# A change to a kernel

A Trainium2 kernel in raw Bass. Each change is traced through the code before it is run; then its result is given, and at the end why.

## The inputs

From the reference program:

~~~python
D_MODEL = 1024
BATCH = 1
SEQ = 256
DEPTH = 2
GRID_W = 64
CTX_LEN = 256
HEAD_DIM = 64
MIX_WIDTH = D_MODEL
FOURIER_GROUPS = 4
FOURIER_WIDTH = MIX_WIDTH // 4
FOURIER_GROUP_DIM = FOURIER_WIDTH // FOURIER_GROUPS
GQA_HEADS = (MIX_WIDTH // 2) // HEAD_DIM
GQA_KV_HEADS = GQA_HEADS // 4
NA_HEADS = (MIX_WIDTH // 4) // HEAD_DIM
NA_WIN_H = 8
NA_WIN_W = 16
Q_BLOCK = 128
ROPE_THETA = 10000.0
ROPE_PAIRS_PER_AXIS = HEAD_DIM // 4
D_FF = 256 * math.ceil(8 * D_MODEL / 3 / 256)
N_BRANCHES = 3
N_MOD = 9
EPS = 1e-6
GQA_Q_WIDTH = GQA_HEADS * HEAD_DIM
GQA_KV_WIDTH = GQA_KV_HEADS * HEAD_DIM
NA_WIDTH = NA_HEADS * HEAD_DIM
PROJ_SPLITS = tuple(int(v) for v in np.cumsum([FOURIER_WIDTH, GQA_Q_WIDTH, GQA_KV_WIDTH, GQA_KV_WIDTH, NA_WIDTH, NA_WIDTH, NA_WIDTH]))
IN_PROJ_WIDTH = PROJ_SPLITS[-1] + N_BRANCHES * D_MODEL
kernel_name = "hybrid_gated_mixer_dit_block"
_drawn_inputs = setup_inputs
def setup_inputs(seed: int = 0) -> dict:
    key = jax.random.key(seed)
    ks = jax.random.split(key, 24)
    f32 = jnp.float32
    L, D = DEPTH, D_MODEL
    def w(k, shape, fan_in, gain=1.0):
        return (gain * fan_in ** -0.5) * jax.random.normal(k, shape, f32)
    def g(k, shape):
        return 1.0 + 0.02 * jax.random.normal(k, shape, f32)
    return {
        "x": jax.random.normal(ks[0], (BATCH, SEQ, D), f32),
        "c": jax.random.normal(ks[1], (BATCH, D), f32),
        "ctx": jax.random.normal(ks[2], (BATCH, CTX_LEN, D), f32),
        "c_ctx": jax.random.normal(ks[3], (D,), f32),
        "mod_w": w(ks[4], (L, D, N_MOD * D), D, 0.5),
        "mod_b": 0.01 * jax.random.normal(ks[5], (L, N_MOD * D), f32),
        "norm_ffn1": g(ks[6], (L, D)),
        "ffn1_w_in": w(ks[7], (L, D, 2 * D_FF), D),
        "ffn1_w_out": w(ks[8], (L, D_FF, D), D_FF),
        "norm_mix": g(ks[9], (L, D)),
        "w_in": w(ks[10], (L, D, IN_PROJ_WIDTH), D),
        "q_norm": g(ks[11], (L, HEAD_DIM)),
        "k_norm": g(ks[12], (L, HEAD_DIM)),
        "na_rpb": 0.1 * jax.random.normal(ks[13], (L, NA_HEADS, 2 * NA_WIN_H - 1, 2 * NA_WIN_W - 1), f32),
        "w_fourier": w(ks[14], (L, FOURIER_WIDTH, D), FOURIER_WIDTH),
        "w_gqa_out": w(ks[15], (L, GQA_Q_WIDTH, D), GQA_Q_WIDTH),
        "w_na_out": w(ks[16], (L, NA_WIDTH, D), NA_WIDTH),
        "w_o": w(ks[17], (L, D, D), D),
        "norm_ffn2": g(ks[18], (L, D)),
        "ffn2_w_in": w(ks[19], (L, D, 2 * D_FF), D),
        "ffn2_w_out": w(ks[20], (L, D_FF, D), D_FF),
        "final_norm": g(ks[21], (D,)),
    }
def setup_inputs(seed=0):
    import zlib
    import numpy as np
    out = dict(_drawn_inputs(seed))
    spreads = {}
    factors = {'mod_b': 5.071,
     'norm_ffn1': 8.0,
     'norm_mix': 8.0,
     'q_norm': 8.0,
     'k_norm': 8.0,
     'na_rpb': 8.0,
     'norm_ffn2': 8.0,
     'final_norm': 2.756}
    for name, (base, spread) in spreads.items():
        noise = np.random.default_rng([zlib.crc32(name.encode()), seed]).standard_normal(out[name].shape)
        drawn = base * np.exp(spread * noise) if base else spread * noise
        out[name] = __import__('jax').numpy.asarray(drawn.astype(out[name].dtype))
    for name, factor in factors.items():
        out[name] = (out[name] * factor).astype(out[name].dtype)
    return out
~~~

## The kernel

This version passes the check below. Parts that the changes do not touch are left out, as marked.

~~~python
from contextlib import ExitStack
import numpy as np
import concourse.bass as bass
from concourse import mybir
F32 = mybir.dt.float32
F32R = mybir.dt.float32r
ALU = mybir.AluOpType
ACT = mybir.ActivationFunctionType
AX_X = mybir.AxisListType.X
P = 128
D = 1024
DC = D // P
SEQ = 256
CTX = 256
TOK = SEQ + CTX
# ... lines 16 to 58 left out
def build(nc, t, out):
# ... lines 60 to 88 left out
    def head_tokens(l, kind):
        return SEQ if l == DEPTH - 1 and kind in ("q", "nq", "f") else TOK
# ... lines 91 to 94 left out
    def late_tokens(l):
        return SEQ if l == DEPTH - 1 else TOK
    def norm_tokens(k):
        return TOK if k < 5 else SEQ
# ... lines 99 to 105 left out
    def wide_parts(s):
        first = N_START * MG + s * WIDE
        parts, at = [], 0
        while at < WIDE:
# ... lines 110 to 148 left out
    x = sb("x", [P, DC, TOK])
    u_hi = sb("u_hi", [P, DC, TOK], F32R)
    u_lo = sb("u_lo", [P, DC, TOK], F32R)
# ... lines 152 to 154 left out
    sq = sb("sq", [P, 2, TOK])
    ssq = sb("ssq", [P, TOK])
    root = sb("root", [P, TOK])
    rstd = sb("rstd", [P, TOK])
    tmp = sb("tmp", [P, 4, TOK])
# ... lines 160 to 171 left out
    eps_col = sb("eps_col", [P, 1])
# ... lines 173 to 175 left out
    rsum = sb("rsum", [P, 2, 2])
    rstd_col = sb("rstd_col", [P, 2 * TOK // P])
# ... lines 178 to 180 left out
    with ExitStack() as st:
        h_hi = place(st, "h_hi", [P, FH, TOK], F32R)
        h_lo = place(st, "h_lo", [P, FH, TOK], F32R)
        sg = place(st, "sg", [P, 2, TOK])
        hf = place(st, "hf", [P, 2, TOK])
        place(st, "pad_first", [P, DC * U_GAP])
        mod_w = place(st, "mod_w", [P, 2, WIDE])
    with ExitStack() as st:
        place(st, "pad_hidden", [P, 2 * FH * TOK])
        first_hi_f = place(st, "first_hi_f", [P, DC, SEQ + U_GAP], F32R)
        place(st, "pad_mod", [P, 2 * WIDE + DC * U_GAP])
        first_lo_f = place(st, "first_lo_f", [P, DC, SEQ + U_GAP], F32R)
    with ExitStack() as st:
        first_hi_m = place(st, "first_hi_m", [P, DC, SEQ + U_GAP], F32R)
        first_lo_m = place(st, "first_lo_m", [P, DC, SEQ + U_GAP], F32R)
    with ExitStack() as st:
        tok_rows = place(st, "tok_rows", [P, 2 * TT, D])
        mod_first = place(st, "mod_first", [P, N_START, DC, MG])
        vec_rows = place(st, "vec_rows", [V_ROWS, DEPTH, P])
    with ExitStack() as st:
        y_rows = place(st, "y_rows", [P, TT, D])
    with ExitStack() as st:
        cat_hi = place(st, "cat_hi", [P, DC, TOK], F32R)
        cat_lo = place(st, "cat_lo", [P, DC, TOK], F32R)
        with ExitStack() as st2:
            qk = place(st2, "qk", [P, 1 + GQA_CHUNKS, TOK])
            nqk = place(st2, "nqk", [P, 4, TOK])
            Vn = place(st2, "Vn", [P, 4, 3 * P])
            bias = place(st2, "bias", [P, TT, NA_HEADS, SEQ])
            with ExitStack() as st3:
                probs = place(st3, "probs", [P, 2, 2, TOK])
                pT = place(st3, "pT", [P, 2, 4, SEQ])
            with ExitStack() as st3:
                dft_tok = place(st3, "dft_tok", [P, 2, TT, SEQ])
                dft_chan = place(st3, "dft_chan", [P, 2 * P])
                fT = place(st3, "fT", [P, 2, TOK])
                Zs = place(st3, "Zs", [P, 2, 4, 2 * P])
        with ExitStack() as st2:
            mg_hi = place(st2, "mg_hi", [P, DC, TOK], F32R)
            mg_lo = place(st2, "mg_lo", [P, DC, TOK], F32R)
            sig = place(st2, "sig", [P, 3, TOK])
    rope_cs = tmp[:, 3, :].rearrange("p (a t) -> p a t", a=2)
    vT = tmp[:, 0:3, :]
    def wo_bank(m):
        return 6 if m == 1 else 2 + m % 2
    def first_sig(j, n):
        return (sq[:, 0, 0:n], sq[:, 1, 0:n], root[:, 0:n])[j]
    def y_cols(d):
        return tmp[:].rearrange("p a (b n) -> p (a b) n", n=SEQ)[:, d, :].rearrange("p a n -> p (a n)")
    def head_sq(c, n):
        return (sq[:, 0, 0:n], sq[:, 1, 0:n], tmp[:, 2, 0:n])[c % 3]
    bank = ctx.enter_context(nc.psum_tensor("bank", [P, 8, 512], F32))
    vec_bank = bank[:, 4, 0:DEPTH * V_ROWS].rearrange("p (l r) -> p l r", l=DEPTH)
# ... lines 234 to 240 stand in the diff
    early_loaded = [S(f"early_loaded{i}") for i in range(RING)]
    rows_loaded = [S(f"rows_loaded{i}") for i in range(2)]
    vec_loaded = S("vec_loaded")
    ident_loaded = S("ident_loaded")
    const_loaded = S("const_loaded")
    def wait(eng, s, value):
        if not (isinstance(value, int) and value <= 0):
            eng.wait_ge(s, value)
    def turns(eng, n, body, peel=False):
        lo = int(peel)
        for q in range(lo):
            body(q)
        if n - lo > 1:
            with eng.Fori(lo, n) as i:
                body(i)
        elif n - lo == 1:
            body(lo)
    def bodies(eng, n, body, mods, peel=False):
        if mods:
            for i in range(n):
                body(i)
        else:
            turns(eng, n, body, peel)
    def finished(ph, j, c, i=0, per=0):
        return ph.at(j, c, i, per)[1] + 1
    def ffn_step(l, f, half):
        return ((2 * l + f - 1) * 2 + half) * FH
    def out_step(l, f, half=0):
        return DC + l * 5 * DC + {1: half * DC, 0: 2 * DC, 2: (3 + half) * DC}[f]
    def x_count(k):
        l, w = divmod(k - 1, 3)
        return out_step(l, (1, 0, 2)[w], 0 if w == 1 else 1)
    def norm_of(l, f):
        return 3 * l + {1: 0, 0: 1, 2: 2}[f]
    def phase_of(k):
        l, w = divmod(k, 3)
        return phases[((l, 1, "in", 0), (l, "head"), (l, 2, "in", 0))[w]]
    def bodies_of_mods(l, f, part, half):
        parts = BG_PARTS.get((l, f), {})
        if (part, half) not in parts:
            return None
        names = list(parts)
        first = BG_BASE[l, f] + sum(parts[o] for o in names[:names.index((part, half))])
        lead = 1 if part == "in" and half == 0 and norm_of(l, f) else 0
        return {lead + q: first + q for q in range(parts[part, half])}
    def mods_done(l, f):
        return N_START + sum(BG_COUNT[k] for k in BG_COUNT if k <= (l, f)) // (DC // 2)
    def sums_before(k):
# ... lines 289 to 296 stand in the diff
    def first_x(k):
        if norm_tokens(k) == SEQ:
            return u_hi, u_lo
        return (first_hi_m, first_lo_m) if k % 3 == 2 else (first_hi_f, first_lo_f)
    def first_operand(k, v, cols=slice(0, SEQ)):
        if v:
            return u_hi[:, :, SEQ:TOK], u_lo[:, :, SEQ:TOK]
        return tuple(a[:, :, cols] for a in first_x(k))
    def folded_step(l, f, s):
        return norm_tokens(norm_of(l, f)) == SEQ and not (isinstance(s, int) and s == FH - 1)
    def folded_unit(l, f, half, i, c):
        return norm_tokens(norm_of(l, f)) == SEQ and not (half == 1 and isinstance(i, int) and i == DC // 2 - 1 and c == 1)
    def lo_half(n, hi_, lo_):
        return hi_[:, :, SEQ:TOK] if n == SEQ else lo_[:, :, 0:n]
    def u_lo_of(k):
        return lo_half(norm_tokens(k), u_hi, u_lo)
    def sums_of(at, b):
        return bank[:, at, SEQ * b:SEQ * b + SEQ]
    def first_half(k, u, v):
        return bank[:, first_bank(k) + u, 0:SEQ] if v == 0 else bank[:, 6 + u, 0:SEQ]
    block = ctx.enter_context(nc.Block())
    @block.sync
    def _(sp):
        sp.dma_start(ident[:], t["c_ident"]).then_inc(ident_loaded, 16)
        sp.dma_start(vec_rows[:], t["vec_rows"]).then_inc(vec_loaded, 16)
        for s in range(2):
            rows = (t["x"], t["ctx"])[s]
            sp.dma_start(tok_rows[:, TT * s:TT * s + TT, :], rows.rearrange("(a p) d -> p a d", p=P)).then_inc(rows_loaded[s], 16)
        def load(ph, srcs, j, c, i=0, per=0):
            slot, g, _ = ph.at(j, c, i, per)
            if isinstance(g, int) and RING <= g < 2 * RING:
                sp.wait_ge(S("w_lo_ready"), g + 1)
            else:
                wait(sp, S("w_lo_ready"), (g - RING + 1) * 2)
            for p0, p1, k0, k1, src in srcs:
                sp.dma_start(w_raw[p0:p1, slot, k0:k1, :], src).then_inc(w_loaded[slot], 16)
        def load_first(G):
            g = START_GROUPS[G]
            w = t["mod_w"][0].rearrange("(k p) c -> p k c", p=P)
            for kh in range(2):
                ks = slice(MK * kh, MK * kh + MK)
                sp.dma_start(mod_first[:, g, ks], w[:, ks, MG * g:MG * g + MG]).then_inc(first_loaded[2 * G + kh], 16)
        def load_early(part):
            ks = slice(LO_SPLIT * part, LO_SPLIT * part + LO_SPLIT)
            for q in range(RING):
                col = q % 2 * D_FF + q // 2 * P
                sp.dma_start(w_raw[:, q, ks, :], t["ffn1_w_in"][0].rearrange("(k p) c -> p k c", p=P)[:, ks, col:col + P])\
                  .then_inc(w_loaded[q] if part else early_loaded[q], 16)
# ... lines 345 to 350 left out
        for key in order:
# ... lines 352 to 385 left out
            elif key[1] == "gate":
# ... lines 387 to 390 left out
                def body(i):
                    for j in range(3):
                        load(ph, [(0, P, 0, DC, w[:, :, bass.ds(COL_GATE + j * D + i * P, P)])], j, 0, i, 1)
                    cols = bass.ds(i * P, P)
                    load(ph, [(HD, P, 2, 6, wg[1][:, :, cols]), (0, HD, 2, 6, wg[0][:, :, cols]),
                              (0, P, 0, 2, wf[:, :, cols]), (0, P, 6, 8, wn[:, :, cols])], 3, 0, i, 1)
# ... lines 397 to 410 left out
    def _(pool):
# ... lines 412 to 415 left out
        pool.memset(eps_col[:], EPS).then_inc(S("ones_set"), 1)
# ... lines 417 to 435 left out
                    if ph.g0 == 0 and isinstance(i, int) and i == 0:
                        lo_early(0)
                        lo_early(1)
                        return
                    for c in range(steps):
                        for j in range(2):
                            lo(ph, j, c, i, 2)
                if key[2] == "in":
                    turns(pool, FH // 2, body, peel=ph.g0 == 0)
                    body(FH // 2, 1)
                else:
                    turns(pool, DC // 2, body)
            elif key[1] == "head":
                for idx in range(len(HEAD)):
                    lo(ph, idx, 0)
            elif key[1] == "gate":
                turns(pool, DC, lambda i: [lo(ph, j, 0, i, 1) for j in range(4)])
            else:
                turns(pool, 2, lambda i: [lo(ph, j, c, i, 2) for c in range(2) for j in range(2)])
    @block.scalar
    def _(act):
        def hi(ph, j, c, i=0, per=0):
            slot, g, loaded = ph.at(j, c, i, per)
            n = ph.kd[j]
            act.wait_ge(w_loaded[slot], loaded)
            wait(act, S("w_used"), g - RING + 1)
            act.activation(w_hi[:, slot, 0:n, :], w_raw[:, slot, 0:n, :], ACT.Copy).then_inc(S("w_hi_ready"), 1)
        def hi_early(q, part):
            ks = slice(LO_SPLIT * part, LO_SPLIT * part + LO_SPLIT)
            act.wait_ge(w_loaded[q] if part else early_loaded[q], 16)
            act.activation(w_hi[:, q, ks, :], w_raw[:, q, ks, :], ACT.Copy)\
               .then_inc(S("w_hi_ready") if part else S("early_hi_ready"), 1)
        def first_hi(key):
            ph = phases[key]
            for q in range(2):
                hi(ph, q % ph.nu, q // ph.nu)
        def following(key):
            at = order.index(key) + 1
            return order[at] if at < len(order) else None
        def square_at(M, k, par, m, n):
            act.wait_ge(S("x_done"), M + 1)
            wait(act, S("ssq_added"), sums_before(k) + m - 1)
            act.activation(sq[:, par, 0:n], x[:, bass.ds(m, 1), 0:n].rearrange("p a n -> p (a n)"), ACT.Square).then_inc(S("sq_ready"), 1)
        def first_scaled(k, m, i=0):
            act.wait_ge(S("x_done"), x_count(k) + m + 1 + i * 2)
            for v in range(norm_tokens(k) // SEQ):
                cols = slice(SEQ * v, SEQ * v + SEQ)
                last = act.activation(first_operand(k, v)[0][:, bass.ds(m + i * 2, 1)].rearrange("p a n -> p (a n)"),
# ... lines 484 to 489 stand in the diff
            act.activation(root[:, 0:n], bank[:, 4, 0:n], ACT.Sqrt, bias=eps_col[:, 0:1]).then_inc(S("root_ready"), 1)
        def norm(k, key=None):
            n = norm_tokens(k)
            if k:
                ph = phases[key]
                root_of(k)
                for q in (3,) if k % 3 == 2 else (2, 3):
                    hi(ph, q % ph.nu, q // ph.nu)
            for d in range(DC):
                if k == 0 and d == DC // 2:
                    copy_mod(2)
                    hi_early(0, 1)
                    hi_early(1, 1)
                    copy_mod(3)
                    load_mod(BG_BASE[0, 1])
                q = DC * k + d
                if k == 0 and d % (DC // 2) == 0:
                    act.wait_ge(S("start_shift"), 2 * d // DC + 1)
                act.wait_ge(S("t_ready"), q + 1)
                for v in range(n // SEQ):
                    if k and SEQ * v + SEQ == n:
                        if d < DC - 1:
                            act.wait_ge(S("first_used"), (DC - 1) * (k - 1) + d + 1)
                        else:
                            act.wait_ge(S("w_used"), finished(ph, 1 % ph.nu, 1 // ph.nu))
                    cols = slice(SEQ * v, SEQ * v + SEQ)
                    last = act.activation(u_hi[:, d, cols], scaled_chunk(k, d, v), ACT.Identity, bias=colB[:, k, v, d:d + 1])
                    if k == 0 and d == 0 and v == 0:
                        last.then_inc(S("u_hi_stream"), 1)
                last.then_inc(S("u_hi_done"), 1)
                if k == 0 and d < 3:
                    hi_early(d + 1, 0)
                if k == 0 and d == DC - 1:
                    hi_early(2, 1)
                    hi_early(3, 1)
                if k and n == SEQ and d == DC - 3:
                    hi(ph, 4 % ph.nu, 4 // ph.nu)
            if k:
                act.wait_ge(S("rstd_spread"), k + 1)
                act.activation(rstd[:, 0:n], bank[:, 5, 0:n], ACT.Copy).then_inc(S("rstd_copied"), 1)
                for q in (4, 5) if n == TOK else (5,):
                    hi(ph, q % ph.nu, q // ph.nu)
        def load_mod(G):
            act.wait_ge(S("mod_mm"), 2 * G)
            s, b = wide_of(G)
            for par in range(2):
                for at, l, col, n in wide_parts(s):
                    w = t["mod_w"][l].rearrange("(k p) c -> p k c", p=P)
# ... lines 538 to 542 left out
        def ffn(l, f):
            k = norm_of(l, f)
            n = norm_tokens(k)
            nxt = norm_of(l, f) + 1
            if (l, f) in BG_BASE and k:
                act.wait_ge(S("u_ready"), DC * k + 1)
                load_mod(BG_BASE[l, f])
            def next_mod(mods, i):
                if mods and i in mods and mods[i] + 1 < BG_BASE[l, f] + BG_COUNT[l, f]:
                    load_mod(mods[i] + 1)
            for half in (0, 1):
                key = (l, f, "in", half)
                ph = phases[key]
                mods = bodies_of_mods(l, f, "in", half)
                s0 = ffn_step(l, f, half)
                def silu(s, c, i=0):
                    if folded_step(l, f, s):
                        act.wait_ge(S("gate_added"), half * (FH - 1) + s)
                    else:
                        act.wait_ge(S("w_used"), finished(phases[l, f, "in", half], 1, c, i, 2))
                    b = (s0 + c) % 2
                    wait(act, S("h_prod"), s0 + s - 1)
                    gate = sums_of(6, b) if folded_step(l, f, s) else bank[:, 2 * b + 1, 0:n]
                    act.activation(sg[:, b, 0:n], gate, ACT.Silu).then_inc(S("silu_ready"), 1)
                def first_silu():
                    act.wait_ge(S("gate_scaled"), 2 * l + f - 1)
                    for v in range(n // SEQ):
                        cols = slice(SEQ * v, SEQ * v + SEQ)
                        last = act.activation(sg[:, s0 % 2, cols], sg[:, s0 % 2, cols], ACT.Silu, bias=shift_sum[:, 1, v:v + 1])
                    last.then_inc(S("silu_ready"), 1)
                def body(i):
                    start = half == 0 and isinstance(i, int) and i == 0
                    for c in range(2):
                        if start and c == 0:
                            if not k:
                                for j in range(2):
                                    hi(ph, j, 2)
                        elif not start:
                            for j in range(2):
                                hi(ph, j, c + 1, i, 2)
                        if c == 1:
                            next_mod(mods, i)
                        if start and c == 0 and k:
                            first_silu()
                        else:
                            silu(c + i * 2, c, i)
                bodies(act, FH // 2, body, mods, peel=half == 0)
                first_hi(following(key))
                silu(FH - 1, FH - 1)
                key = (l, f, "out", half)
# ... lines 593 to 598 stand in the diff
                        hi(ph, j, c)
                def body(i, tail=False):
                    for c in range(2):
                        if not (tail and c + ahead > 1):
                            for j in range(2):
                                hi(ph, j, c + ahead, i, 2)
                        if tail and c == 0 and following(key):
                            first_hi(following(key))
                        if c == 1:
                            next_mod(mods, i)
                        if half == 1:
                            square_at(m0 + c + i * 2, nxt, c, c + i * 2, norm_tokens(nxt))
                            if nxt < 6:
                                first_scaled(nxt, c, i)
                bodies(act, DC // 2 - 1, body, mods, peel=half == 1 and nxt == 1)
                body(DC // 2 - 1, tail=True)
        act.wait_ge(S("vec_ready"), 1)
        act.wait_ge(S("sil_cleared"), 1)
        act.activation(sil[:, :, 0:2].rearrange("p k v -> p v k"), vec[:, 0, V_C:V_C + 2 * DC].rearrange("p (v k) -> p v k", v=2),
                       ACT.Silu).then_inc(S("sil_ready"), 1)
        for a in range(2 * TT):
            act.wait_ge(rows_loaded[a // TT], 16)
            act.activation(u_lo[:, 2 * a:2 * a + 2, :].rearrange("p a n -> p (a n)"), tok_rows[:, a, :], ACT.Square,
                           accum_out=row_sq[:, a:a + 1]).then_inc(S("row_sq_done"), 1)
        act.wait_ge(S("ones_set"), 3)
        act.wait_ge(S("row_sq_done"), 2 * TT)
        act.activation(root[:, 0:2 * TT], row_sq[:], ACT.Sqrt, bias=eps_col[:, 0:1], scale=1.0 / D).then_inc(S("root_ready"), 1)
        for G in range(2):
            copy_mod(G)
        hi_early(0, 0)
        norm(0)
        for l in range(DEPTH):
            ffn(l, 1)
            wait(act, S("o_ready"), job0[l] // 2)
            act.wait_ge(S("mod_mm"), 2 * BG_BASE[l, 1] + 2 * BG_COUNT[l, 1])
            act.dma_start(dft_chan[:], t["c_dft_chan"]).then_inc(S("dft_loaded"), 16)
            act.dma_start(dft_tok[:], t["c_dft_tok"]).then_inc(S("dft_loaded"), 16)
            norm(norm_of(l, 0), (l, "head"))
            ph = phases[l, "head"]
            act.wait_ge(S("u_ready"), DC * (norm_of(l, 0) + 1))
            act.dma_start(rope_cs, t["c_rope"]).then_inc(S("rope_loaded"), 16)
            act.dma_start(bias[:], t["na_bias"][l]).then_inc(S("bias_loaded"), 16)
            def square_head(c):
                n = head_tokens(l, HEAD[QK[c]][0])
                act.wait_ge(S("qk_raw"), 5 * l + c + 1)
                act.activation(head_sq(c, n), qk[:, c, 0:n], ACT.Square).then_inc(S("qk_sq"), 1)
            def root_head(c):
                n = head_tokens(l, HEAD[QK[c]][0])
# ... lines 647 to 649 left out
                act.activation(root[:, 0:n], bank[:, 4, 0:n], ACT.Sqrt, bias=eps_col[:, 0:1]).then_inc(S("qk_root"), 1)
# ... lines 651 to 685 left out
            def exps(q):
                kind, c, up, s = js[q]
                J = job0[l] + q
                keys = TOK if s == 0 else CTX
                act.wait_ge(S("max_ready"), J + 1)
                wait(act, S("pt_ready"), J - 1)
                for b in range(TT):
                    last = act.activation(probs[:, J % 2, b, 0:keys], bank[:, 2 * (J % 2) + b, 0:keys], ACT.Exp,
                                          bias=smax[:, J % 2, b:b + 1], accum_out=rsum[:, J % 2, b:b + 1])
# ... lines 695 to 709 left out
                    copy_head(at, which[:, at - first, :], 7).then_inc(S("fill_copied"), 1)
                    hi_ahead(at + RING)
                elif kind == "gate":
                    n = late_tokens(l)
                    act.wait_ge(S("qk_normed"), 5 * (l + 1))
                    act.wait_ge(S("w_used"), finished(phases[l, "gate"], at, 0, 0, 1))
                    act.activation(first_sig(at, n), bank[:, 7, 0:n], ACT.Copy).then_inc(S("fill_copied"), 1)
                    if at < 2:
                        hi_ahead(len(HEAD) + at + RING)
                elif kind == "vt":
                    copy_vn(at)
            for p, (middle, before, after) in enumerate(between(l)):
                for up in (0, 1):
                    if p:
                        copy_pt(2 * p - 2 + up)
                for up in (0, 1):
                    if p < NP:
                        exps(2 * p + up)
                for u in before + after:
                    evict(u)
            key = (l, "gate")
            ph = phases[key]
            n = late_tokens(l)
            def gate(i, j):
                act.wait_ge(S("w_used"), finished(ph, j, 0, i, 1))
                wait(act, S("prod_done"), DC * l + i)
                act.activation(sig[:, j, 0:n], bank[:, j, 0:n], ACT.Sigmoid).then_inc(S("sig_ready"), 1)
            act.wait_ge(S("fill_copied"), 9 * (l + 1))
            for j in range(3):
                act.activation(first_sig(j, n), first_sig(j, n), ACT.Sigmoid).then_inc(S("sig_ready"), 1)
            def body(i, last=False):
                hi(ph, 2, 0, i, 1)
                gate(i, 0)
                hi(ph, 3, 0, i, 1)
                gate(i, 1)
                if not last:
                    hi(ph, 0, 1, i, 1)
                    gate(i, 2)
                    hi(ph, 1, 1, i, 1)
                else:
                    first_hi((l, "wo"))
                    gate(i, 2)
            with act.Fori(1, DC - 1) as i:
                body(i)
            body(DC - 1, last=True)
            key = (l, "wo")
            ph = phases[key]
            k = norm_of(l, 2)
# ... lines 758 to 768 stand in the diff
                norm(k + 1, (l + 1, 1, "in", 0))
        act.wait_ge(S("row_ms"), 1)
        act.activation(root[:, 0:TT], bank[:, 4, 0:TT], ACT.Sqrt, bias=eps_col[:, 0:1]).then_inc(S("root_ready"), 1)
        act.wait_ge(S("row_rstd"), 1)
        for a in range(TT):
            act.wait_ge(S("yt_first"), a + 1)
            act.activation(y_rows[:, a, 0:512], bank[:, 2 * a, :], ACT.Copy, scale=rstd[:, a:a + 1]).then_inc(S("y_rows_act"), 1)
    @block.vector
    def _(dve):
        chain = [0]
        def link(ins):
            chain[0] += 1
            ins.then_inc(S("dve_chain"), 1)
            dve.wait_ge(S("dve_chain"), chain[0])
        def columns_scale(k, d0=0, d1=DC):
            l, w = k // 3, k % 3
            a0, a1 = 3 * DC * w + DC + d0, 3 * DC * w + DC + d1
            both = lambda cols: cols.unsqueeze(1).to_broadcast([P, 2, d1 - d0])
            rows = vec if k else vec_bank
            gain = rows[:, l, V_N1 + DC * w + d0:V_N1 + DC * w + d1]
            link(dve.tensor_tensor(colA[:, k, :, d0:d1], modcol[:, l, :, a0:a1], both(rows[:, l, a0:a1]), ALU.add))
            link(dve.scalar_tensor_tensor(out=colA[:, k, :, d0:d1], in0=colA[:, k, :, d0:d1], scalar=1.0, in1=both(gain),
                                          op0=ALU.add, op1=ALU.mult))
        def columns_shift(k, d0=0, d1=DC):
            l, w = k // 3, k % 3
            b0, b1 = 3 * DC * w + d0, 3 * DC * w + d1
            rows = vec if k else vec_bank
            return dve.tensor_tensor(colB[:, k, :, d0:d1], modcol[:, l, :, b0:b1],
                                     rows[:, l, b0:b1].unsqueeze(1).to_broadcast([P, 2, d1 - d0]), ALU.add)
        def columns_norm(k):
            columns_shift(k)
            columns_scale(k)
            shift = colB[:, k].rearrange("p v d -> p d v")
            shift_hi, shift_lo = first_operand(k, 0, slice(SEQ, SEQ + 2))
            link(dve.tensor_copy(shift_hi, shift))
            dve.tensor_tensor(shift_lo, shift, shift_hi.bitcast(F32), ALU.subtract)\
               .then_inc(S("shift_ready"), 1)
        def columns_gate(k):
            l, w = k // 3, k % 3
            for v in range(2):
                o = 3 * DC * w + 2 * DC
                link(dve.tensor_tensor(colG[:, k, v, :], modcol[:, l, v, o:o + DC], vec[:, l, o:o + DC], ALU.add))
                if w != 1:
                    link(dve.tensor_scalar(colG[:, k, v, :], colG[:, k, v, :], 0.5, None, ALU.mult))
        def add_squares(k, m, par, n):
            if last_direct(k, m):
                return
# ... lines 816 to 818 left out
        def first_split(k, m, i=0):
            dve.wait_ge(S("first_hi_done"), DC * (k - 1) + m + 1 + i * 2)
            for v in range(norm_tokens(k) // SEQ):
# ... lines 822 to 826 left out
        def rstd_of(k):
            n = norm_tokens(k)
# ... lines 829 to 833 left out
        def scale(k, d, v):
            cols = slice(SEQ * v, SEQ * v + SEQ)
            return dve.scalar_tensor_tensor(out=scaled_chunk(k, d, v), in0=x[:, d, cols], scalar=colA[:, k, v, d:d + 1],
                                            in1=bank[:, 5, cols], op0=ALU.mult, op1=ALU.mult)
        def remainder(k, d, v):
            cols = slice(SEQ * v, SEQ * v + SEQ)
            return dve.scalar_tensor_tensor(out=u_lo_of(k)[:, d, cols], in0=scaled_chunk(k, d, v), scalar=colB[:, k, v, d:d + 1],
                                            in1=u_hi[:, d, cols].bitcast(F32), op0=ALU.add, op1=ALU.subtract)
        def start_norm():
            def scaled(d, vs=(0, 1)):
                if d >= DC // 2 + 1:
                    dve.wait_ge(S("u_ready"), d - 2)
                for v in vs:
                    last = scale(0, d, v)
                if vs[-1] == 1:
                    last.then_inc(S("t_ready"), 1)
            def left(d):
                for v in range(2):
                    if d == 0 and v == 0:
                        dve.wait_ge(S("u_hi_stream"), 1)
                    else:
                        dve.wait_ge(S("u_hi_done"), d + 1)
                    last = remainder(0, d, v)
                last.then_inc(S("u_ready"), 1)
            half = DC // 2
            dve.wait_ge(S("rstd_spread"), 1)
            start_scale(0)
            scaled(0)
            scaled(1)
            start_shift(0)
            scaled(2, (0,))
            left(0)
            scaled(2, (1,))
            scaled(3, (0,))
            left(1)
            scaled(3, (1,))
            left(2)
            left(3)
            start_scale(1)
            scaled(half)
            scaled(half + 1)
            start_shift(1)
            scaled(half + 2)
            for d in range(half, DC):
                left(d)
                if d == half:
                    scaled(DC - 1)
        def norm(k):
            n = norm_tokens(k)
            rstd_of(k)
            dve.wait_ge(S("rstd_spread"), k + 1)
            def scaled(d):
                if d >= 3:
                    dve.wait_ge(S("u_ready"), DC * k + d - 2)
                for v in range(n // SEQ):
# ... lines 889 to 898 stand in the diff
                last.then_inc(S("u_ready"), 1)
            dve.wait_ge(S("rstd_copied"), k)
            ph = phase_of(k)
            dve.wait_ge(S("w_used"), finished(ph, 1 % ph.nu, 1 // ph.nu))
            b = first_bank(k)
            link(dve.tensor_copy(shift_sum[:], bank[:, b:b + 2, SEQ:SEQ + 2]))
        def mod_extract(G, layer, group):
            dve.wait_ge(S("mod_turned"), G + 1)
            parts = bank[:, 7, :].rearrange("p (a j r) -> p r a j", a=MGC, j=4)[:, 0:2]
            dve.tensor_reduce(modcol[:, layer, :, bass.ds(group * MGC, MGC)], parts, AX_X, ALU.add).then_inc(S("mod_kept"), 1)
        def wide_extract(mods, i):
            if not (mods and i in mods and wide_of(mods[i])[1] == DC // 2 - 1):
                return
            G = mods[i]
            dve.wait_ge(S("mod_mm"), 2 * G + 2)
            link(dve.transpose(mod_part[:], bank[:, 6, :]))
            rows = mod_part[:].rearrange("p (a r) -> p r a", r=32)[:, 0:2]
            parts = wide_parts(wide_of(G)[0])
            for at, l, col, n in parts:
                last = dve.tensor_copy(modcol[:, l, :, col // P:(col + n) // P], rows[:, :, at // P:(at + n) // P])
                if at + n < WIDE:
                    link(last)
            last.then_inc(S("mod_kept"), 1)
        def add_halves(at, sums):
            return dve.tensor_reduce(sums, bank[:, at, :].rearrange("p (h n) -> p n h", h=2), AX_X, ALU.add)
        def update_halves(done, b, m, k, count):
            dve.wait_ge(S("w_used"), done)
            xs = x[:, bass.ds(m, 1), 0:SEQ].rearrange("p a n -> p (a n)")
            for h, added in ((0, "x_half_done"), (1, "x_done")):
                if h:
                    dve.wait_ge(S("x_half_done"), count)
                dve.scalar_tensor_tensor(out=xs, in0=bank[:, b, SEQ * h:SEQ * h + SEQ], scalar=colG[:, k, 0, bass.ds(m, 1)],
                                         in1=xs, op0=ALU.mult, op1=ALU.add).then_inc(S(added), 1)
        def update(done, b, m, k, n):
            dve.wait_ge(S("w_used"), done)
            for v in range(n // SEQ):
                cols = slice(SEQ * v, SEQ * v + SEQ)
                xs = x[:, bass.ds(m, 1), cols].rearrange("p a n -> p (a n)")
                last = dve.scalar_tensor_tensor(out=xs, in0=bank[:, b, cols], scalar=colG[:, k, v, bass.ds(m, 1)],
                                                in1=xs, op0=ALU.mult, op1=ALU.add)
            last.then_inc(S("x_done"), 1)
        def ffn(l, f):
            k = norm_of(l, f)
            n = norm_tokens(k)
            nxt = k + 1
            for half in (0, 1):
                s0 = ffn_step(l, f, half)
                mods = bodies_of_mods(l, f, "in", half)
# ... lines 947 to 964 left out
                def first_hidden():
                    b = s0 % 2
                    dve.wait_ge(S("w_used"), finished(phases[l, f, "in", 0], 1, 0))
                    for u, (dst, done) in ((1, (sg, "gate_scaled")), (0, (hf, "up_scaled"))):
                        for v in range(n // SEQ):
                            cols = slice(SEQ * v, SEQ * v + SEQ)
                            last = dve.tensor_tensor(dst[:, b, cols], first_half(k, u, v), rstd[:, cols], ALU.mult)
                        last.then_inc(S(done), 1)
                    dve.wait_ge(S("up_scaled"), 2 * l + f - 1)
                    dve.wait_ge(S("silu_ready"), s0 + 1)
                    for v in range(n // SEQ):
                        cols = slice(SEQ * v, SEQ * v + SEQ)
                        last = dve.scalar_tensor_tensor(out=hf[:, b, cols], in0=hf[:, b, cols], scalar=shift_sum[:, 0, v:v + 1],
                                                        in1=sg[:, b, cols], op0=ALU.add, op1=ALU.mult)
# ... lines 979 to 993 left out
                else:
                    if k < 5:
                        dve.wait_ge(S("mod_kept"), wide_done(nxt // 3, (nxt % 3 * 3 + 2) * D))
                        columns_norm(nxt)
                    link(dve.memset(ssq[:], 0.0))
                m0 = out_step(l, f, half)
                mods = bodies_of_mods(l, f, "out", half)
                def body(i):
                    for c in range(2):
                        done = finished(phases[l, f, "out", half], 1, c, i, 2)
                        if folded_unit(l, f, half, i, c):
                            update_halves(done, 4 + c, c + i * 2, k, half * DC + c + 1 + i * 2)
                        else:
                            update(done, 4 + c, c + i * 2, k, n)
                        if half == 1:
                            add_squares(nxt, c + i * 2, c, norm_tokens(nxt))
                            if nxt < 6:
                                first_split(nxt, c, i)
# ... lines 1012 to 1017 left out
                bodies(dve, DC // 2 - 1, body, mods, peel=half == 1 and nxt == 1)
# ... lines 1019 to 1040 left out
        for l in range(DEPTH):
# ... lines 1042 to 1044 left out
            def raw(c):
# ... lines 1046 to 1048 left out
                if c < 2:
                    for v in range(n // SEQ):
                        cols = slice(SEQ * v, SEQ * v + SEQ)
                        last = dve.tensor_tensor(qk[:, c, cols], first_half(k, idx, v), rstd[:, cols], ALU.mult)
                    link(last)
                    for v in range(n // SEQ):
                        cols = slice(SEQ * v, SEQ * v + SEQ)
                        last = dve.tensor_scalar(qk[:, c, cols], qk[:, c, cols], shift_sum[:, idx, v:v + 1], None, ALU.add)
# ... lines 1057 to 1059 left out
            def head_rows(c):
                n = head_tokens(l, HEAD[QK[c]][0])
                cols = 2 * n // P
                dve.wait_ge(S("qk_root"), 5 * l + c + 1)
                link(dve.reciprocal(rstd_col[:, 0:cols], root[:, 0:cols]))
                dve.tensor_copy(rstd[:, 0:n].rearrange("p (a d) -> p a d", d=HD), rstd_col[:, 0:cols].unsqueeze(2).to_broadcast([P, cols, HD]))\
# ... lines 1066 to 1078 left out
            def rope(c):
# ... lines 1080 to 1082 left out
                link(dve.tensor_tensor(ssq[:, SEQ:TOK], qk[:, c, 0:SEQ], rope_cs[:, 0, :], ALU.mult))
                dve.tensor_tensor(qk[:, c, 0:SEQ], ssq[:, SEQ:TOK], ssq[:, 0:SEQ], ALU.add).then_inc(S("qk_ready"), 1)
# ... lines 1085 to 1101 left out
            def maximum(q):
                kind, c, up, s = js[q]
                J = job0[l] + q
                keys = TOK if s == 0 else CTX
# ... lines 1106 to 1154 left out
            def normalise(q):
                kind, c, up, s = js[q]
                J = job0[l] + q
                keys = TOK if s == 0 else CTX
                dve.wait_ge(S("exp_done"), J + 1)
                link(dve.reciprocal(rrec[:, J % 2, :], rsum[:, J % 2, :]))
# ... lines 1161 to 1196 left out
            def body(i):
                def gated(j):
                    dve.wait_ge(S("sig_ready"), 3 * MG0 + j + 1 + i * 3)
                    gates = first_sig(j, n) if isinstance(i, int) and i == 0 else sig[:, j, 0:n]
                    return dve.tensor_tensor(tmp[:, j, 0:n], bank[:, 3 + j, 0:n], gates, ALU.mult)
# ... lines 1202 to 1206 left out
                dve.tensor_tensor(tmp[:, 3, 0:n], tmp[:, 0, 0:n], tmp[:, 1, 0:n], ALU.add).then_inc(S("sum_step"), 1)
# ... lines 1208 to 1211 left out
                dve.tensor_tensor(tmp[:, 3, 0:n], tmp[:, 3, 0:n], tmp[:, 2, 0:n], ALU.add).then_inc(S("sum_step"), 1)
                dve.wait_ge(S("sum_step"), 2 * MG0 + 2 + i * 2)
                ms = mg_hi[:, bass.ds(i, 1), 0:n].rearrange("p a n -> p (a n)")
                dve.tensor_copy(ms, tmp[:, 3, 0:n]).then_inc(S("mg_hi_done"), 1)
                dve.wait_ge(S("mg_hi_done"), MG0 + 1 + i)
                dve.tensor_tensor(mg_lo[:, bass.ds(i, 1), 0:n].rearrange("p a n -> p (a n)"), tmp[:, 3, 0:n],
# ... lines 1218 to 1223 left out
            for m in range(DC):
                update(finished(phases[l, "wo"], m % 2, m // 2), wo_bank(m), m, k, late_tokens(l))
                add_squares(k + 1, m, m % 2, norm_tokens(k + 1))
# ... lines 1227 to 1238 left out
    def _(pe):
# ... lines 1240 to 1264 left out
        def pair(ph, units, dsts, n, k, first=True):
# ... lines 1266 to 1273 left out
            for kk in range(DC):
# ... lines 1275 to 1280 left out
                for u, (s, d, nn) in enumerate(zip(slots, dsts, n)):
                    ends = kk == 0, kk == DC - 1
                    if not early and norm_tokens(k) == SEQ:
# ... lines 1284 to 1286 left out
                    else:
                        xh, xl = first_operand(k, 0, slice(0, SEQ + 2))
                        last = three_of(bank[:, d, 0:SEQ + 2], s, kk, xh[:, kk], xl[:, kk], *ends)
                        if nn == TOK:
# ... lines 1291 to 1294 left out
                if early:
                    if kk < DC - 1:
                        last.then_inc(S("first_used"), 1)
                    if kk == MEAN_AT[sum(n)]:
                        mean_square(k)
                    if kk == SPREAD_AT[sum(n)]:
# ... lines 1301 to 1332 left out
        def token_sums(k):
            direct = last_direct(k, DC - 1)
            pe.wait_ge(S("ssq_added"), sums_before(k + 1))
            for a in range(norm_tokens(k) // P):
# ... lines 1337 to 1344 left out
        def spread(k):
            n = norm_tokens(k)
# ... lines 1347 to 1374 left out
        def ffn(l, f):
            k = norm_of(l, f)
            n = norm_tokens(k)
            for half in (0, 1):
# ... lines 1379 to 1405 left out
                m0 = out_step(l, f, half)
# ... lines 1407 to 1454 left out
        for l in range(DEPTH):
# ... lines 1456 to 1576 left out
            def scores(p):
                kind, c, _, s = js[2 * p]
                keys = slice(0, TOK) if s == 0 else slice(SEQ, TOK)
                nk = TOK if s == 0 else CTX
# ... lines 1581 to 1702 left out
            m0 = out_step(l, 0)
# ... lines 1704 to 1752 left out
    both = np.stack([np.cos(b) * norm, -np.sin(b) * norm])
# ... lines 1754 to 1790 left out
~~~

## The check

Each version is built for the chip and then run in the instruction-level simulator with its race detector on. The run must end, and the outputs must be finite and agree with the reference within bounds. A version can fail by a data race, a semaphore race, a deadlock, NaN or inf, wrong values, a read of memory that it has not written, or a refusal by the build. The simulator fills memory that was never written with NaN and refuses most reads of bytes that still belong to an earlier tile.

## Change 1, to the kernel above

~~~diff
--- before.py
+++ after.py
@@ -234,7 +234,13 @@
     START_BANKS = ((2, 0), (3, 3), (7, 7))
     def scaled_chunk(k, d, v):
         cols = slice(SEQ * v, SEQ * v + SEQ)
-        return bank[:, START_BANKS[d][v], cols] if k == 0 and d < len(START_BANKS) else tmp[:, d % 3, cols]
+        if k == 0 and d < len(START_BANKS):
+            return bank[:, START_BANKS[d][v], cols]
+        if k == 4:
+            return bank[:, 2 + v, SEQ:TOK] if d % 3 == 2 else bank[:, (4, 7)[d % 3], cols]
+        if k == 5:
+            return bank[:, (4, 6, 7)[d % 3], cols]
+        return tmp[:, d % 3, cols]
     w_loaded = [S(f"w_loaded{i}") for i in range(RING)]
     mod_loaded = [S(f"mod_loaded{i}") for i in range(2)]
     first_loaded = [S(f"first_loaded{i}") for i in range(2 * N_START)]
@@ -289,8 +295,8 @@
         return DC * (k - 1) - max(k - 5, 0)
     def last_direct(k, m):
         return norm_tokens(k) == SEQ and isinstance(m, int) and m == DC - 1
-    MEAN_AT = {2 * TOK: 1, TOK + SEQ: 2, 2 * SEQ: 1}
-    SPREAD_AT = {2 * TOK: 3, TOK + SEQ: 4, 2 * SEQ: 4}
+    MEAN_AT = {2 * TOK: 1, TOK + SEQ: 2, 2 * SEQ: 3}
+    SPREAD_AT = {2 * TOK: 3, TOK + SEQ: 4, 2 * SEQ: 5}
     def first_bank(k):
         l, w = divmod(k, 3)
         return 0 if w == 1 else 2 * (ffn_step(l, (1, 0, 2)[w], 0) % 2)
@@ -484,6 +490,8 @@
                                       x[:, bass.ds(m + i * 2, 1), cols].rearrange("p a n -> p (a n)"),
                                       ACT.Copy, scale=colA[:, k, v, bass.ds(m + i * 2, 1)])
             last.then_inc(S("first_hi_done"), 1)
+        def load_root():
+            act.activation(rsum[:, 0, 0:1], eps_col[:, 0:1], ACT.Sqrt)
         def root_of(k):
             n = norm_tokens(k) // P
             act.wait_ge(S("ms_ready"), k)
@@ -593,6 +601,8 @@
                 ph = phases[key]
                 mods = bodies_of_mods(l, f, "out", half)
                 m0 = out_step(l, f, half)
+                if half == 1 and nxt == 6:
+                    load_root()
                 ahead = 2 if half == 1 and n == SEQ else 1
                 for c in range(1, ahead):
                     for j in range(2):
@@ -758,11 +768,17 @@
             nph = phases[following(key)]
             ahead = [(ph, q) for q in range(2, DC)] + [(nph, q) for q in range(3)]
             hi(ph, 0, 1)
+            if norm_tokens(k) == SEQ:
+                load_root()
             for m in range(DC):
                 p_, q = ahead[m + 1]
                 hi(p_, q % 2, q // 2)
-                square_at(out_step(l, 0) + m, k, m % 2, m, norm_tokens(k))
-                first_scaled(k, m)
+                if last_direct(k, m):
+                    first_scaled(k, m)
+                    square_at(out_step(l, 0) + m, k, m % 2, m, norm_tokens(k))
+                else:
+                    square_at(out_step(l, 0) + m, k, m % 2, m, norm_tokens(k))
+                    first_scaled(k, m)
             norm(k, following(key))
             ffn(l, 2)
             if l + 1 < DEPTH:
@@ -889,10 +905,13 @@
                     last = scale(k, d, v)
                 last.then_inc(S("t_ready"), 1)
             scaled(0)
+            done = 1
             for d in range(DC):
                 q = DC * k + d
-                if d + 1 < DC:
-                    scaled(d + 1)
+                ahead = 2 if k >= 4 and d else 1
+                while done < min(DC, d + ahead + 1):
+                    scaled(done)
+                    done += 1
                 dve.wait_ge(S("u_hi_done"), q + 1)
                 for v in range(n // SEQ):
                     last = remainder(k, d, v)
~~~

### Trace

1. Hunks in order.
 - `scaled_chunk`: for k=4, chunks go to bank 4, bank 7, or the upper halves of banks 2 and 3. For k=5 they go to banks 4, 6 and 7. Other k keep `tmp`, apart from the `START_BANKS` chunks of k=0.
 - `MEAN_AT` and `SPREAD_AT` for `2 * SEQ` move from 1 and 4 to 3 and 5.
 - `load_root` is added: an ACT Sqrt from `eps_col` into `rsum[:, 0, 0:1]`, with no increment.
 - It is called before the out phase when `half == 1 and nxt == 6`, and before the `wo` loop when `norm_tokens(k) == SEQ`.
 - In the `wo` loop, `first_scaled` precedes `square_at` at m=7 when direct.
 - DVE `norm`: the scale lookahead becomes 2 for k>=4 and d>0.

2. Shapes of `scaled_chunk`. `norm_tokens(4)` is 512, so v is 0 and 1. d%3=0 gives bank 4 columns 0:256 and 256:512, d%3=1 the same in bank 7, and d%3=2 bank 2 and bank 3, columns 256:512. `norm_tokens(5)` is 256, so v is 0 only and columns 0:256 are used. Every case is [P, 256] fp32, within one 2 KiB bank.

3. Operand legality. `scale` has in0 = `x` in SBUF and in1 = bank 5, one PSUM tensor input, with a 4-byte PSUM output. `remainder` has in0 = PSUM chunk and in1 = `u_hi` in SBUF, again one PSUM tensor. The Trainium skill's PSUM page permits one PSUM tensor input on VectorE and requires 4-byte writes; both hold. ACT reads the chunk from PSUM, which is allowed.

4. Lookahead, by hand for k=4 (base 32). Before the loop: scaled(0), done=1.
 - d=0: ahead is 1, scaled(1), done=2; remainder(0) raises `u_ready` to 33.
 - d=1: limit 4, so scaled(2) and scaled(3). scaled(3) waits `u_ready` >= 32+3-2=33, already due from remainder(0). It reuses slot 0, whose ACT reader finished before `u_hi_done` 33.
 - d=4: scaled(6) waits 36, which remainder(3) supplies; slot 0 again, last holding chunk 3.
 - d=5: scaled(7) waits 37, from remainder(4), slot 1.
 - d=6, 7: the limit is 8, nothing new.
 Is any wait ahead of its own increment on DVE? scaled(d+2) needs base+d, and remainder(d-1) precedes it. No cycle, and each of three slots is released before reuse.

5. Can ACT stall the lookahead? ACT chunk d waits `t_ready` base+d+1, and then `first_used` or `w_used` from PE's early pair. PE's early pair uses `first_operand`, produced before the norm. Its `spread` needs `rstd`, which DVE makes in `rstd_of` before any scaled call. No loop arises from the greater depth.

6. Bank 4 in both norms. ACT's root activation reads `bank[:, 4, 0:n]` in the k=0 form; DVE starts writing only after `rstd_spread` k+1, which follows ACT's root, DVE's rstd and PE's spread. The bodies of `rstd_of`, `mean_square` and `spread` are left out, but that data chain is forced by the value itself. Bank 5 is not in any slot list, so the scale input and the later `rstd` copy stay intact.

7. Does the early pair use a slot bank? `first_half` puts v=0 in `first_bank(k) + u` and v=1 in 6+u. For k=4, `first_bank` is 0: banks 0 and 1, and bank 6 if unit 0 covers 512 tokens, bank 7 if unit 1 does. In layer 1, q units cover 256 tokens. The `TOK + SEQ` key says one of the two is full width. The `HEAD` list is left out, so which one is cannot be read. `qk` has 1+GQA_CHUNKS chunks and `raw` treats c<2 as this pair, which fits K plus one Q. K as unit 0 leaves bank 7 free; no printed line contradicts it.

8. Second pair for k=4, banks 2 and 3. If it is two Q units of 256 tokens, PE writes columns 0:256 while DVE and ACT use 256:512. The bytes are disjoint. A first matmul clears written-bits over the bank, not data, and VectorE values do not depend on the bits. On silicon the PSUM page says that same bank and quadrant accesses at the same time collide. Is this treated as a race here? The kernel shown already lets DVE and ACT use the two halves of bank 6 in `sums_of(6, b)` with alternating b; whether `gate_added` of the next step waits for the previous Silu read is on left-out lines. If it does not, that points to byte granularity for one engine pair, but does not prove it for PE. This stays open.

9. Banks for k=5: `ffn_step(1, 2, 0)` is 6·FH, even, so `first_bank` is 0: banks 0 and 1. v=1 is absent, so 6 and 7 are not written by the early pair. The `wo` phase used bank 6 at m=1, read by DVE's own `update`, long before. Bank 7's last fill read by ACT precedes the sigmoids that DVE awaited in `sig_ready`. After the norm, `sums_of(6, b)` is produced behind `gate_added`, after the norm chunks. Background mod matmuls also use bank 6; the folded gate sums occupy it in this ffn, so no such mods fit there, though `BG_PARTS` is left out.

10. Earlier content of banks 2 and 3 for k=4: ffn(1,1) gates, read by ACT's Silu, whose `silu_ready` DVE consumed for the product. Ordered before DVE's new writes.

11. `MEAN_AT` 3 and `SPREAD_AT` 5 both lie below kk=7, with mean before spread. Does early kk=2 or 3 depend on the root? Those steps need `first_hi_done` and the split, issued inside the `wo` loop. ACT's `root_of` waits `ms_ready`; PE reaches it at kk=3 regardless. ACT chunks wait on `first_used`, which PE keeps raising. No cycle.

12. Swap at m=7. `first_scaled(5, 7)` waits `x_done` x_count+8, raised by DVE `update(7)`. `square_at(7)` waits the same `x_done`, and `ssq_added` base+6, from adds 0 to 5. DVE's `add_squares(7)` returns at once (`last_direct`), then `first_split` waits `first_hi_done`, now supplied sooner. `sq_ready` still counts to the same total. Order between the two does not alter data: one writes `u_hi`, the other `sq`.

13. `load_root` writes `rsum`. The last reader is DVE's `reciprocal(rrec..., rsum...)`, linked on `dve_chain`. Before `wo`, ACT has waited `prod_done` in layer 1's gate loop, which DVE raises after attention. So the read is complete. The accum_out write by ACT came before that read. The second call, in ffn(1,2) out, follows all attention; only ACT's own dummy write precedes it, and ACT's `ms_ready` wait in `root_of(5)` lies between the two. Nobody reads the value later. For layer 0, `norm_tokens(2)` is 512, so no call falls before layer 1's exps.

14. Is `eps_col` written? The pool memset raises `ones_set`, and ACT waited `ones_set` 3 before its first root. Sqrt of 1e-6 is finite.

15. Aliasing for k=5: `u_lo_of(5)` is `u_hi[:, :, 256:512]`, which also holds the shift columns 256:258 for the early pair. The remainder of chunk d waits `u_hi_done`, which follows `first_used` d+1 (or `w_used` for d=7). The deeper lookahead moves only `scale`, not `remainder`, so this guard is unchanged.

16. Weighing. No certain fault appears on the printed lines. The riskiest access is the k=4 use of banks 2, 3 and 7 beside PE's head units, resting on left-out unit orders; slot reuse itself is closed by `dve.wait_ge(S("u_ready"), DC * k + d - 2)`. The forecast is a pass, with a data race in those banks as the main alternative.

Verdict before the run: it passes the check (chance of passing: 79 in 100).

### Result

The version failed with a data race.

~~~text
PsumBankConflict: PSUM bank conflict (core 0): PE WRITE(bank) and the earlier DVE WRITE(bank) both use PSUM bank 2, partitions 0-31, and nothing orders them: the earlier instruction is DVE instruction #905 and engine PE is only synchronized with DVE instructions through #904.
Prior Instruction I-6454 : DVE TensorScalarPtr out=[dt.float32@bank_set+1280:[[4096, 128], [1, 256]]] in=[dt.float32@x_set+1024:[[4096, 128], [1, 256]], dt.float32@colA_set+66:[[96, 128], [1, 1]], dt.float32@bank_set+2560:[[4096, 128], [1, 256]]] op0=AluOpType.mult reverse0=False op1=AluOpType.mult reverse1=False apply_transpose=False is_tensor_scalar_addr=False is_scalar_tensor_tensor=True is_tensor_tensor_scan=False negate_second_output=False 
Current Instruction I-14424 :  PE Matmult wait:S[u_ready]>=33 out=[dt.float32@bank_set+1024:[[4096, 128], [1, 256]]] in=[dt.float32r@u_hi_set:[[4096, 128], [1, 256]], dt.float32r@w_hi_set:[[4096, 128], [1, 128]]] start_tensor_calc=True stop_tensor_calc=False tile_size=(128, 128) tile_position=(0, 0) 
~~~

## Trying a fix

Step 8 left this open: bank_set+1280 is bank 2, column 256, DVE's chunk d=2; PE writes bank_set+1024 after `u_ready` 33, which only frees chunk 0. Disjoint columns still share a bank. The third k=4 slot, bank 3 included, must leave both; `tmp[:, 2]` is its previous, PE-free home.

~~~diff
--- before.py
+++ after.py
@@ -237,6 +237,6 @@
         if k == 0 and d < len(START_BANKS):
             return bank[:, START_BANKS[d][v], cols]
-        if k == 4:
-            return bank[:, 2 + v, SEQ:TOK] if d % 3 == 2 else bank[:, (4, 7)[d % 3], cols]
+        if k == 4 and d % 3 < 2:
+            return bank[:, (4, 7)[d % 3], cols]
         if k == 5:
             return bank[:, (4, 6, 7)[d % 3], cols]
~~~

Chunks 2 and 5 of k=4 return to `tmp[:, 2, cols]`, so the norm no longer touches banks 2 and 3. The deeper lookahead still releases each slot through `u_ready`, and counts and space are unchanged. Banks 4 and 7 stay in use; PE likely reaches them again only after all chunks are consumed. The remaining risk is a left-out head unit in those banks, or a k=5 conflict that this stop hid. Chance of passing: 82 in 100.

The patched version passed the check.

The run confirms the cure: the reported k=4 conflict with PE in bank 2 is gone, and the check found no second fault; the patched version was not run on a chip. The message names bank 2 alone. That bank 3 had to be left too, and that PE returns to banks 4 and 7 late enough, rests on left-out lines. Chunks 2 and 5 give up their PSUM place. "PE-free" claims too much: `vT = tmp[:, 0:3, :]` shares that slot and its users are left out; what counts is that `tmp` lies in SBUF.

## Why change 1 failed

The Trainium skill's PSUM page sets the rule: two engines' accesses must be kept in order by bank and 32-partition quadrant, not by bytes. Before the change this norm kept its chunks in SBUF, where no bank is shared. A chip would be harmed if the accesses overlap in time: the page measures `PSUM_COLLISION` for a TensorE write against a VectorE write at disjoint columns (one host), with colliding VectorE writes mostly dropped.

The trace in hindsight. Step 8 found the place, and cited the skill's bank and quadrant rule, then left the matter open because `sums_of(6, b)` seemed to show two engines sharing bank 6. It never established that those accesses are unordered, and the lines that raise `gate_added` are left out, so they prove nothing about granularity. The message, with columns 0:256 and 256:512 of bank 2, shows that the check goes by bank. Step 16 then forecast a pass over a conflict still open.

Step 4 already held the order: remainder(0) raises `u_ready` to 33, then scaled(2) follows. Placed beside step 8, it shows that a consumer released by the first chunk is not ordered by that release after the new bank 2 write. That PE is such a consumer is seen only in the message's `wait:S[u_ready]>=33`; the PE lines with that wait are left out. The printed choice of `SEQ:TOK` for `d % 3 == 2`, where the other chunks use `cols`, also pointed to another user of the lower halves. The deeper lookahead is not the cause, since one chunk ahead also issues scaled(2) after remainder(0); the patched version keeps it and passes.

Step 6 wrongly calls the root activation "the k=0 form": it stands in `root_of(k)`, which `norm` calls only under `if k:`. Step 10 wrongly puts gates in both banks 2 and 3: `bank[:, 2 * b + 1, 0:n]` puts them in banks 1 and 3.

To carry over. When scratch moves into the unused half of a PSUM bank, check order against every other engine's use of that bank and quadrant, not against byte overlap. A matmul released by the first chunk's semaphore count is not, by that wait alone, ordered after scratch writes issued later for other chunks.
